# A change to a kernel

A Trainium2 kernel in raw Bass. Each change is traced through the code before it is run; then its result is given, and at the end why.

## The inputs

From the reference program:

~~~python
D_MODEL = 1024
BATCH = 1
SEQ = 512
DEPTH = 1
HG_HEADS = 8
HG_DK = 128
HG_DV = D_MODEL // HG_HEADS
HG_KW = HG_HEADS * HG_DK
HG_VW = HG_HEADS * HG_DV
CHUNK = 64
CV_WIDTH = D_MODEL
CV_GROUPS = 8
CONV_K = 3
PROJ_WIDTHS = (HG_KW, HG_KW, HG_VW, HG_VW, CV_WIDTH, CV_WIDTH, CV_WIDTH, D_MODEL, D_MODEL)
PROJ_W = sum(PROJ_WIDTHS)
SPLIT_IDX = tuple(int(v) for v in np.cumsum(PROJ_WIDTHS)[:-1])
N_KEYS = 128
N_EXPERTS = N_KEYS * N_KEYS
PK_HEADS = 8
PK_DKEY = 256
PK_HALF = PK_DKEY // 2
PK_TOPK = 16
PEER_BLOCK = 128
PLE_DIM = 256
LN_EPS = 1e-5
RMS_EPS = 1e-6
ALPHA = (2.0 * DEPTH) ** 0.25
BETA = (8.0 * DEPTH) ** -0.25
kernel_name = "hybrid_hgrn2_shortconv_peer_deepnorm"
_drawn_inputs = setup_inputs
def setup_inputs(seed: int = 0) -> dict:
    key = jax.random.key(seed)
    ks = jax.random.split(key, 20)
    f32 = jnp.float32
    nrm = lambda k, shape, s: jax.random.normal(k, shape, f32) * s
    return {
        "x": nrm(ks[0], (BATCH, SEQ, D_MODEL), 1.0),
        "p": nrm(ks[1], (DEPTH, BATCH, SEQ, PLE_DIM), 1.0),
        "w_in": nrm(ks[2], (DEPTH, D_MODEL, PROJ_W), D_MODEL ** -0.5),
        "lb_param": nrm(ks[3], (DEPTH + 1, HG_KW), 0.5),
        "hg_norm_g": 1.0 + nrm(ks[4], (DEPTH, HG_VW), 0.02),
        "conv_w": nrm(ks[5], (DEPTH, CONV_K, CV_WIDTH), CONV_K ** -0.5),
        "conv_b": nrm(ks[6], (DEPTH, CV_WIDTH), 0.02),
        "w_branch_a": nrm(ks[7], (DEPTH, HG_VW, D_MODEL), BETA * HG_VW ** -0.5),
        "w_branch_b": nrm(ks[8], (DEPTH, CV_WIDTH, D_MODEL), BETA * CV_WIDTH ** -0.5),
        "w_out": nrm(ks[9], (DEPTH, D_MODEL, D_MODEL), BETA * D_MODEL ** -0.5),
        "ln1_g": 1.0 + nrm(ks[10], (DEPTH, D_MODEL), 0.02),
        "ln1_b": nrm(ks[11], (DEPTH, D_MODEL), 0.02),
        "pk_w_q": nrm(ks[12], (DEPTH, D_MODEL, PK_HEADS * PK_DKEY), D_MODEL ** -0.5),
        "pk_sub_keys": nrm(ks[13], (DEPTH, PK_HEADS, 2, N_KEYS, PK_HALF), PK_HALF ** -0.5),
        "pk_u": nrm(ks[14], (DEPTH, N_EXPERTS, D_MODEL), D_MODEL ** -0.5),
        "pk_v": nrm(ks[15], (DEPTH, N_EXPERTS, D_MODEL), BETA),
        "ln2_g": 1.0 + nrm(ks[16], (DEPTH, D_MODEL), 0.02),
        "ln2_b": nrm(ks[17], (DEPTH, D_MODEL), 0.02),
        "ple_w_gate": nrm(ks[18], (DEPTH, D_MODEL, D_MODEL), D_MODEL ** -0.5),
        "ple_w_proj": nrm(ks[19], (DEPTH, PLE_DIM, D_MODEL), PLE_DIM ** -0.5),
    }
def setup_inputs(seed=0):
    import zlib
    import numpy as np
    out = dict(_drawn_inputs(seed))
    spreads = {}
    factors = {'hg_norm_g': 5.348, 'conv_b': 4.018, 'ln2_g': 3.176, 'ln2_b': 3.194}
    for name, (base, spread) in spreads.items():
        noise = np.random.default_rng([zlib.crc32(name.encode()), seed]).standard_normal(out[name].shape)
        drawn = base * np.exp(spread * noise) if base else spread * noise
        out[name] = __import__('jax').numpy.asarray(drawn.astype(out[name].dtype))
    for name, factor in factors.items():
        out[name] = (out[name] * factor).astype(out[name].dtype)
    return out
~~~

## The kernel

This version passes the check below. Parts that the changes do not touch are left out, as marked.

~~~python
from contextlib import ExitStack
import concourse.bass as bass
import numpy as np
from concourse import mybir
P = 128
F32 = mybir.dt.float32
F32R = mybir.dt.float32r
U32 = mybir.dt.uint32
ALU = mybir.AluOpType
ACT = mybir.ActivationFunctionType
AX_X = mybir.AxisListType.X
CW = 2 * P
def build(nc, x, x_t, p_t, w_a, w_in, vec_cols, w_branch_a, w_branch_b, w_out,
# ... lines 14 to 16 left out
    KT = D // P
# ... lines 18 to 32 left out
    with ctx:
# ... lines 34 to 173 left out
        psum = ctx.enter_context(nc.psum_tensor("psum", [P, 8, 512], F32))
# ... lines 175 to 190 left out
        hi_done, lo_done, unit_done = sem("hi_done"), sem("lo_done"), sem("unit_done")
        f_sig, lnf_done, cum_done = sem("f_sig"), sem("lnf_done"), sem("cum_done")
        mid_done, dif_done = sem("mid_done"), sem("dif_done")
        ep_done, en_done, em_done = sem("ep_done"), sem("en_done"), sem("em_done")
        qe_done, ke_done = sem("qe_done"), sem("ke_done")
        vT_done, sgo_done, ogs_done = sem("vT_done"), sem("sgo_done"), sem("ogs_done")
        ych_done, ycl_done, mixh_done = sem("ych_done"), sem("ycl_done"), sem("mixh_done")
        vtr_done, ktr_done, a_done = sem("vtr_done"), sem("ktr_done"), sem("a_done")
        vtok_done, ktok_done, att_done = sem("vtok_done"), sem("ktok_done"), sem("att_done")
        ds_done, st_done, o_done = sem("ds_done"), sem("st_done"), sem("o_done")
        sqh_done, sql_done = sem("sqh_done"), sem("sql_done")
        sq_done, rms_done, rln_done, rr_done = sem("sq_done"), sem("rms_done"), sem("rln_done"), sem("rr_done")
        on_done, oT_done = sem("on_done"), sem("oT_done")
        pad_done = sem("pad_done")
        cv_step = [sem(f"cv_step{i}") for i in range(2)]
        stored = sem("stored")
        t_done = sem("t_done")
        t_dve, t_act = sem("t_dve"), sem("t_act")
        merged = sem("merged")
        keys_in = sem("keys_in")
        ln1_in = sem("ln1_in")
        ln_step, ln_var, ln_root, ln_rec = sem("ln_step"), sem("ln_var"), sem("ln_root"), sem("ln_rec")
        x1_done = sem("x1_done")
        x1_cur = sem("x1_cur")
        row_in = [sem(f"row_in{i}") for i in range(len(o_uv))]
        dot_done, gelu_done, coef_done = sem("dot_done"), sem("gelu_done"), sem("coef_done")
        diag_done, v_used, v_half = sem("diag_done"), sem("v_used"), sem("v_half")
        tk, exp_done, idx_done = sem("tk"), sem("exp_done"), sem("idx_done")
        rec_done, weight_done = sem("rec_done"), sem("weight_done")
        acc_step = sem("acc_step")
        acc_out = sem("acc_out")
        gate_in, ple_in, ln2_in, p_in = sem("gate_in"), sem("ple_in"), sem("ln2_in"), sem("p_in")
        x2_step, x2_var, x2_root, x2_rec = sem("x2_step"), sem("x2_var"), sem("x2_root"), sem("x2_rec")
        x2_done = sem("x2_done")
        x2_tr, x2T_done = sem("x2_tr"), sem("x2T_done")
        c_mm, c_out = sem("c_mm"), sem("c_out")
        wh_done, wl_done, x2l_done = sem("wh_done"), sem("wl_done"), sem("x2l_done")
        shift_step, half_done, g_sum = sem("shift_step"), sem("half_done"), sem("g_sum")
        g_mm, g_sig, p_mm, fin_step, x3_done = sem("g_mm"), sem("g_sig"), sem("p_mm"), sem("fin_step"), sem("x3_done")
        block = ctx.enter_context(nc.Block())
        TK, TK_DIFF = 25, 17
        STEPS = 15
        def search_rows(i):
            if i == 1:
                return [k // 3 for k in range(STEPS)]
            if i == PKH:
                return [SCORE_ROW[0] + 2 + k // 2 for k in range(STEPS)]
            return [TOPK * (i - 2) + TOPK // 2 + k for k in range(STEPS)]
        UNITS = [(sect, 2 * cp + i) for cp in range(KT // 2) for sect in (6, 5, 4) for i in range(2)]
        UNITS += [(sect, 2 * cp + i) for sect in (7, 8) for cp in range(KT // 2) for i in range(2)]
        UNIT_MM = KT
        QUERY0_ROW = {4: 0, 5: 4, 6: 14, 7: 24}
        X_UNIT = 12
        EARLY = 2
        UNIT_ROW = [[-1] * UNIT_MM] * EARLY
        UNIT_ROW += [[(UNIT_MM * n + i) * 58 // (UNIT_MM * (len(UNITS) - EARLY)) for i in range(UNIT_MM)]
                     for n in range(len(UNITS) - EARLY)]
        UNIT_ROW[EARLY] = [-1] + UNIT_ROW[EARLY][1:]
        UNIT_END = [rows[-1] for rows in UNIT_ROW]
        MERGE_ROW = [58 + n * 23 // 128 for n in range(16 * KT)]
        OUT_ROW = [83 + n * 11 // 96 for n in range(4 * (TB - 1) * KT)]
        NORM_ROW = [None] + [OUT_ROW[-1] + 1 + 2 * b for b in range(1, TB)]
        TURN_ROW = [None] + [NORM_ROW[b] + 3 for b in range(1, TB)]
        Q0 = TURN_ROW[-1] + 2
        QUERY_ROW = [[Q0 + (n * 5 // 16 if h == 0 else 6 + n * 6 // 16 if h == 1 else 17 + 14 * (h - 2) + n * 9 // 16)
                      for n in range(2 * KT)] for h in range(PKH)]
        SCORE_ROW = [QUERY_ROW[h][-1] + 2 for h in range(PKH)]
        SEARCH = [(i, search_rows(i)) for i in range(1, ITEMS)]
# ... lines 259 to 265 stand in the diff
                return k % 2 == 0 if 4 <= k <= 30 else 30 < k <= 104 and k % 3 == 1
            return k % 4 == 0 and 4 <= k <= 30
        SHARED = [r for r in range(ROWS) if shared(r)]
        SHARED_LAG = 1
        JOBS_FIRST = OUT_ROW[-1]
        ACC_ROW = [BLOCK_ROWS * b + t for b, t in enumerate((BLOCK_ROWS - 2, 118, 44, 44))]
        def shared_to(b):
            return len([q for q in SHARED if q < BLOCK_ROWS * (b + 1)])
        def v_count(r):
            return min(r + 1, ROWS - 1) - len([q for q in SHARED if q <= r])
        def v_reader(r):
            if r in SHARED:
                return acc_step, SHARED.index(r) + 1
            return v_used, v_count(r)
        MERGE_UV, QUERY_UV = 6, (7, 8)
        MERGE_R, QUERY_R = BLOCK_ROWS - 2 - 5 * (UV + 1), QUERY_ROW[-1][-1] + 11
        def uv_slots():
            last = {i: i - UV for i in range(UV)}
            slots = []
            for r in range(ROWS):
                if r == MERGE_R:
                    last[MERGE_UV] = r - ROWS
                if r == BLOCK_ROWS:
                    del last[MERGE_UV]
                if r == QUERY_R:
                    for n, i in enumerate(QUERY_UV):
                        last[i] = n - ROWS
                s = min(last, key=last.get)
                last[s] = r
                slots.append(s)
            return slots
        UV_SLOT = uv_slots()
        def row_uv(r):
            return uv[UV_SLOT[r]]
        def row_loaded(r):
            return row_in[UV_SLOT[r]], 16 * UV_SLOT[:r + 1].count(UV_SLOT[r])
        def row_previous(r):
            return max((q for q in range(r) if UV_SLOT[q] == UV_SLOT[r]), default=None)
        FIN_TURN = 5
        FIN_GATE = [8 + n for n in range(2 * KT)]
        FIN_P = [FIN_GATE[-1] + 2 + n for n in range(4)]
        P_BANK = (6, 4)
        LAST_PARTS = [(0, 512), (512, 768), (768, 1024)]
        LAST_BANK = (2, 3, 0)
        C_ROW = [2 * BLOCK_ROWS + 46 + 2 * n for n in range(4 * KT)]
        X1_ROW = BLOCK_ROWS * (TB - 1) + 36
        HI_ROW = [ROWS - 18 + n for n in range(KT)]
        GAIN, BIAS = 3 * HEADS + 4 * KT, 3 * HEADS + 5 * KT
        CONSTS = 12
        STATES = 2 * TB - 3
        wait_regs = {}
        def wait_apart(eng, semaphore, value):
            if not isinstance(value, int):
                if eng not in wait_regs:
                    wait_regs[eng] = eng.alloc_register("wait_value")
                eng.reg_mov(wait_regs[eng], value)
                value = wait_regs[eng]
                eng.wait_ge(consts, CONSTS)
            eng.wait_ge(semaphore, value)
        Q, FZ, IV, OG, CB, CC, CHH, GA, GB = range(9)
        A_UNITS = 4 * HEADS
        def unit_a(h, j):
            return 4 * h + j
        Z_PARTS = [(CHH, 0), (CC, 0), (CB, 0), (CHH, 1), (CC, 1), (CB, 1), (GA, 0), (GA, 1), (GB, 0), (GB, 1)]
        Z_BANK = [0, 1, 2, 0, 1, 2, 0, 1, 2, 0]
        LOADS = [(("a", hp, j), j) for hp in range(HEADS // 2) for j in range(4)]
        LOADS += [(("z", m, i), Z_SLOT[m % 3] + i) for m in range(len(Z_PARTS)) for i in range(2)]
        LOADS += [(("branch0", n, i), (0, 2, 8, 10)[n] + i) for n in range(4) for i in range(2)]
        LOADS += [(("out0", 0, i), 4 + i) for i in range(2)]
        LOADS += [(("unit", n), n) for n in range(2)]
        LOADS += [(("out0", 1, i), 2 + i) for i in range(2)]
        LOADS += [(("query", 0, h), (4, 5, 2)[h % 3]) for h in range(PKH)]
        LOADS += [(("unit", n), n - 2 if n < 4 else (n - 2) % 3) for n in range(2, len(UNITS) // 2)]
        LOADS += [(("merge", m), m % 3) for m in range(8)]
        LOADS += [(("out", c), (c + 2) % 3) for c in range(4)]
        LOADS += [(("query", 1, h), h % 2) for h in range(PKH)]
        SLOT = dict(LOADS)
        def loaded(*name):
            names = [n for n, slot in LOADS if slot == SLOT[name]]
            return raw_in[SLOT[name]], 16 * (names.index(name) + 1)
        def blocks(pc):
            return range(*PIECES[pc])
        USES, BANK = [], []
        def use(bk, *name):
            USES.append(name)
            BANK.append(bk)
        for m in range(len(Z_PARTS)):
            if m == 5:
                use(3, "ut", 0)
                use(6, "cbt", 0)
            if m == 7:
                use(7, "ut", 1)
            if m == 8:
                use(4, "cbt", 1)
            use(Z_BANK[m], "z", m)
        use(5, "branch0", 0)
        use(6, "branch0", 1)
        use(7, "branch0", 2)
        use(4, "branch0", 3)
        for kh in range(2):
            use(5 + kh, "mixt", kh)
        use(7, "out0", 0)
        use(4, "out0", 1)
        UNIT_BANK = (0, 1, 4, 5)
        for n in range(EARLY):
            use(UNIT_BANK[n % 4], "unit", n)
        for kh in range(2):
            use(6 + kh, "turn", 0, 0, kh)
        for h in range(4):
            for i in range(4):
                use(6 + i % 2, "query", 0, h, i)
        for r in range(UNIT_END[-1] + 1):
            for h in range(4, PKH):
                for i in range(4):
                    if r == QUERY0_ROW[h] + 2 * (i // 2):
                        use(6 + i % 2, "query", 0, h, i)
            for n in range(len(UNITS)):
                if r == UNIT_END[n]:
                    use(UNIT_BANK[n % 4], "unit", n)
        rest = [("merge", 1, c, i) for c in range(4) for i in range(4)]
        rest += [("out", 1, c, b) for c in range(4) for b in blocks(1)]
        rest += [("turn", 1, b, kh) for b in blocks(1) for kh in range(2)]
        for n, name in enumerate(rest):
            use(4 + (n + 2) % 4, *name)
        for h in range(PKH):
            for i in range(4):
                use(4 + i % 2, "query", 1, h, i)
        USE = {name: n for n, name in enumerate(USES)}
        def by_vector_engine(u):
            if u[0] == "z":
                return Z_PARTS[u[1]][0] == CC
            if u[0] == "unit":
                return UNITS[u[1]][0] in (CC, CB)
            return u[0] in ("ut", "cbt", "branch0", "mixt", "out0", "merge", "out")
        def bank(r):
            return BANK[r]
        def t_reader(r):
            vector = by_vector_engine(USES[r])
            n = len([u for u in USES[:r + 1] if by_vector_engine(u) == vector])
            return (t_dve if vector else t_act), n
        ZT = len(Z_PARTS)
        TILES = [("z", m) for m in range(ZT)] + [("branch0", 2), ("branch0", 3), ("out0", 0), ("out0", 1)]
        def z_raw(m):
            if m >= ZT:
                return (raw_g[:, 0:2], raw_g[:, 2:4], raw_w[:], raw[:, 2:4])[m - ZT]
            s = Z_SLOT[m % 3]
            return raw_y[:] if s == 6 else raw[:, s:s + 2]
        def z_buf(n):
            return n % ZQ if n < ZQ * ZT else (0, 1, 4, 5)[n % ZQ]
        def z_read(n):
            m, kq = divmod(n, ZQ)
            return (t_done, USE[TILES[m]] + 1) if kq == ZQ - 1 else (zk_done, (ZQ - 1) * m + kq + 1)
        def last_in(bk):
            return max(r for r in range(len(USES)) if bank(r) == bk)
        def chunk_end(m):
            if m < 8:
                return USE["merge", 1, m // 2, 2 * (m % 2) + 1] + 1
            return USE["out", 1, m - 8, TB - 1] + 1
        @block.sync
        def _(sp):
            def load(j, hp):
                src = w_a[j, bass.ds(hp, 1)].rearrange("a p h k n -> p (a h) k n")
                sp.dma_start(raw_a[:, j], src).then_inc(raw_in[j], 16)
            sp.dma_start(raw_a[:, 0, 0], w_a[0, 0, :, 0]).then_inc(first_in[0], 16)
            for i in range(2, len(X_PARTS)):
                a, b = X_PARTS[i]
                sp.dma_start(x_raw[:, a:b, :], x_t[:, a:b, :]).then_inc(xt_in[i], 16)
            sp.dma_start(vecs[:], vec_cols).then_inc(vecs_in, 16)
            for j in range(1, 4):
                sp.dma_start(raw_a[:, j, 0], w_a[j, 0, :, 0]).then_inc(first_in[j], 16)
            for j in range(4):
                sp.dma_start(raw_a[:, j, 1], w_a[j, 0, :, 1]).then_inc(raw_in[j], 16)
            sp.dma_start(x0_sb[:], xf[:, 0, :]).then_inc(x_in[0], 16)
            with sp.Fori(1, HEADS // 2) as hp:
                for j in range(4):
                    wait_apart(sp, lo_done, 8 * hp - 8 + 5 + j)
                    load(j, hp)
            def fetch(src, *name):
                sp.dma_start(slot(SLOT[name]), src).then_inc(raw_in[SLOT[name]], 16)
            for m, (sect, q) in enumerate(Z_PARTS):
                for i in range(2):
                    if m == 0:
                        sp.wait_ge(xl_done, KT)
                    elif m < 3:
                        sp.wait_ge(lo_done, unit_a(HEADS - 1, 2 * (m - 1) + i) + 1)
                    else:
                        sp.wait_ge(zl_done, ZQ * (m - 2))
                    fetch(w_in[sect - CB, 2 * q + i], "z", m, i)
# ... lines 454 to 465 left out
            def unit_fetch(n):
                sect, c = UNITS[2 * n]
                fetch(w_in[sect - CB, c // 2], "unit", n)
# ... lines 469 to 482 left out
            sp.wait_ge(t_done, USE["unit", 1] + 1)
# ... lines 484 to 487 left out
            sp.wait_ge(t_done, USE["unit", 3] + 1)
# ... lines 489 to 497 left out
            for n in range(4, len(UNITS) // 2):
                if n == 4:
                    sp.wait_ge(t_done, USE["query", 0, 5, 1] + 1)
                elif n < 7:
                    sp.wait_ge(t_done, USE["unit", 2 * (n - 3) + 1] + 1)
                else:
                    sp.wait_ge(t_done, USE["unit", 2 * (n - 3) + 1] + 1)
# ... lines 505 to 509 left out
            def tail_fetch(m, src, *name):
                if m < 3:
                    sp.wait_ge(t_done, USE["unit", len(UNITS) - 5 + 2 * m] + 1)
# ... lines 513 to 587 left out
        def _(act):
# ... lines 589 to 678 left out
            def z_out(m):
                sect, q = Z_PARTS[m]
                r = USE["z", m]
                act.wait_ge(t_done, r + 1)
                if sect in (GA, GB):
                    act.wait_ge(oT_done, HEADS)
                    dst, f = (ga_tok if sect == GA else gb_tok)[:, q * HW:(q + 1) * HW], ACT.Sigmoid
                elif sect == CHH:
# ... lines 687 to 742 left out
                act.wait_ge(*t_reader(USE["cbt", q]))
                nc.scalar.activation(yc_hi[:, 4 * q:4 * q + 4, :], ycT[:, 4 * q:4 * q + 4, 0:P], ACT.Copy).then_inc(ych_done, 1)
            def mix_high(kh):
                r = USE["mixt", kh]
                act.wait_ge(t_done, r + 1)
                nc.scalar.activation(mix_hi[:, 4 * kh:4 * kh + 4, :].rearrange("p k t -> p (k t)"), B[bank(r)][:],
                                     ACT.Copy).then_inc(mixh_done, 1)
            def unit_out(n):
                sect, c = UNITS[n]
                r = USE["unit", n]
                act.wait_ge(t_done, r + 1)
                src = B[bank(r)][:, 0:SEQ - P]
                if sect == CHH:
                    if c >= 2:
                        act.wait_ge(cv_step[c % 2], 3 * (c // 2))
                    nc.scalar.activation(u_pad[:, c % 2, 0:2], carry[:, c, :], ACT.Copy).then_inc(pad_done, 1)
                    nc.scalar.activation(u_pad[:, c % 2, 2:], src, ACT.Copy).then_inc(t_act, 1)
                else:
                    t = gaT if sect == GA else gbT
                    nc.scalar.activation(t[:, c, P:], src, ACT.Tanh, scale=0.5).then_inc(t_act, 1)
            def turn_out(pc, b):
                for kh in range(2):
                    r = USE["turn", pc, b, kh]
                    act.wait_ge(t_done, r + 1)
                    dst = x1T0[:, 4 * kh:4 * kh + 4, :] if b == 0 else oT[:, 4 * kh:4 * kh + 4, b * P:(b + 1) * P]
                    nc.scalar.activation(dst, B[bank(r)][:].rearrange("p (k t) -> p k t", t=P), ACT.Copy).then_inc(t_act, 1)
            def query_out(pc, h, parts=range(4)):
                bs = blocks(pc)
                n = P * len(bs)
                for i in parts:
                    r = USE["query", pc, h, i]
                    act.wait_ge(t_done, r + 1)
                    src = B[bank(r)][:, 0:n]
                    o = qhT[pc][:, i, 0:n] if i < 2 else scores[:, i - 2, h, bs[0] * P:bs[0] * P + n]
                    nc.scalar.activation(o, src, ACT.Copy).then_inc(t_act, 1)
            def exps_of(i):
                act.wait_ge(tk, TK * i + TK_DIFF)
                nc.scalar.activation(top_e[:], top_e[:], ACT.Exp, accum_out=e_sum[:, 0:1]).then_inc(exp_done, 1)
            def x_current(b):
                if b == 0:
                    act.wait_ge(x1_done, 1)
                    for bk in (2, 3):
                        act.wait_ge(*t_reader(last_in(bk)))
                else:
                    act.wait_ge(dot_done, BLOCK_ROWS * b)
                for i in range(2):
                    nc.scalar.activation(B[2 + i][:], x_of(b)[:, i * 512:(i + 1) * 512], ACT.Copy).then_inc(x1_cur, 1)
            def root_of(n, var, root, twice=False):
                act.wait_ge(var, n + 1)
                nc.scalar.activation(rstd[:, 0:1], mean_var[:, 1:2], ACT.Sqrt,
                                     bias=eps_ln[:, twice:twice + 1]).then_inc(root, 1)
            def row(r):
                i, j = divmod(r, TOPK)
                act.wait_ge(dot_done, r + 1)
                nc.scalar.activation(gelu[:, r % 4:r % 4 + 1], dots[:, r % 32:r % 32 + 1], ACT.Gelu).then_inc(gelu_done, 1)
                act.wait_ge(gelu_done, r + 1)
                if j == 0:
                    act.wait_ge(weight_done, i + 1)
                nc.scalar.activation(coef[:, r % 8:r % 8 + 1], gelu[:, r % 4:r % 4 + 1], ACT.Copy,
                                     scale=weight[:, i % 2, j:j + 1]).then_inc(coef_done, 1)
                if r in SHARED or r == ROWS - 1:
                    return
                n = v_count(r) - 1
                act.wait_ge(coef_done, r + 1)
                if n >= DR:
                    act.wait_ge(v_used, n - DR + 1)
                nc.scalar.activation(diag[:, n % DR, :], ident[:], ACT.Copy,
                                     scale=coef[:, r % 8:r % 8 + 1]).then_inc(diag_done, 1)
            def tail_row(r):
                for h in range(4, PKH):
                    if r == QUERY0_ROW[h] + 1:
                        query_out(0, h, [0, 1])
# ... lines 815 to 821 stand in the diff
                        root_of(b, ln_var, ln_root, True)
                    if r == TURN_ROW[b] + 1:
                        turn_out(1, b)
                for h in range(PKH):
                    for a in range(2):
                        if r == QUERY_ROW[h][KT * a + KT - 1] + 1:
                            query_out(1, h, [a])
                    if r == SCORE_ROW[h] + 1:
                        query_out(1, h, [2, 3])
            def x2_turn_out(b):
                for kh in range(2):
                    act.wait_ge(x2_tr, 2 * b + kh + 1)
                    nc.scalar.activation(x2T[:, 4 * kh:4 * kh + 4, :].rearrange("p k t -> p (k t)"), B[6 + kh][:],
                                         ACT.Copy).then_inc(x2T_done, 1)
            def c_copy(n):
                act.wait_ge(c_mm, n + 1)
                if n == 0:
                    act.wait_ge(t_done, USE["query", 1, PKH - 1, 1] + 1)
                i = n % 2
                nc.scalar.activation((gain_w, bias_w)[n // 2][:, i * 512:(i + 1) * 512], B[6 + i][:],
                                     ACT.Copy).then_inc(c_out, 1)
            def gate_hi(k):
                if k == 0:
                    act.wait_ge(gate_in, 16)
                    act.wait_ge(tk, TK * (ITEMS - 1) + 10)
                nc.scalar.activation(wg_hi[:, k, :], w_gate[:, k, :], ACT.Copy,
                                     scale=vecs[:, GAIN + k:GAIN + k + 1]).then_inc(wh_done, 1)
            def gate_tanh(b, i):
                act.wait_ge(g_mm, 2 * b + i + 1)
                nc.scalar.activation(gate[:, i * 512:(i + 1) * 512], B[6 + i][:], ACT.Tanh, scale=0.5).then_inc(g_sig, 1)
            for n in range(ZQ * ZT, ZQ * (ZT + 1)):
                zh(n)
            for q in range(2):
                yc_high(q)
            for n in range(ZQ * (ZT + 1), ZQ * (ZT + 3)):
                zh(n)
            for kh in range(2):
                mix_high(kh)
            for n in range(ZQ * (ZT + 3), ZQ * (ZT + 4)):
                zh(n)
            root_of(0, ln_var, ln_root)
            for n in range(EARLY):
                unit_out(n)
            turn_out(0, 0)
            query_out(0, 0)
            query_out(0, 1)
            exps_of(0)
            x_current(0)
            query_out(0, 2)
            query_out(0, 3)
            for r in range(ROWS):
                row(r)
                if r % BLOCK_ROWS == BLOCK_ROWS - 1 and r < ROWS - 1:
                    x_current(r // BLOCK_ROWS + 1)
                for i, rows in SEARCH:
                    if r == rows[9] + (i > 1):
                        exps_of(i)
                tail_row(r)
                b, k = divmod(r - BLOCK_ROWS, BLOCK_ROWS)
                if b >= 0:
                    if k == 2:
                        root_of(b, x2_var, x2_root)
                    if k == FIN_TURN + 1:
                        x2_turn_out(b)
                    if k == FIN_GATE[-1] + 1:
                        gate_tanh(b, 0)
                        gate_tanh(b, 1)
# ... lines 889 to 903 left out
        def _(dve):
# ... lines 905 to 1099 left out
            def conv_in(n):
                c = UNITS[n][1]
                r = USE["unit", n]
                u, step = u_pad[:, c % 2], cv_step[c % 2]
                dve.wait_ge(t_done, r + 1)
                dve.wait_ge(*t_reader(USE["unit", n - 2]))
# ... lines 1106 to 1115 left out
            def conv_out(n):
                c = UNITS[n][1]
                r = USE["unit", n]
# ... lines 1119 to 1121 left out
            def merge(pc, c, i):
# ... lines 1123 to 1128 left out
                if i == 0 and c == 0:
                    dve.wait_ge(*t_reader(USE["unit", len(UNITS) - 1]))
# ... lines 1131 to 1305 left out
                r = ROWS - 1
                dve.wait_ge(stored, 16 * (TB - 1))
                dve.wait_ge(coef_done, ROWS)
                for i in range(2):
                    d = slice(i * 512, (i + 1) * 512)
                    if i == 0:
                        dve.wait_ge(v_half, TB)
                    else:
                        dve.wait_ge(v_used, v_count(r))
                    V.scalar_tensor_tensor(out=x2[:, d], in0=row_uv(r)[:, D + i * 512:D + (i + 1) * 512],
                                           scalar=coef[:, r % 8:r % 8 + 1], in1=B[i][:],
                                           op0=ALU.mult, op1=ALU.add).then_inc(acc_out, 1)
            def last_norm():
                n = TB - 1
                norm_stats(x2[:], x2_step, (acc_out, 2 * n + 1))
                for kh in range(2):
                    dve.wait_ge(x2T_done, 2 * n + kh + 1)
                    V.tensor_tensor(x2T_lo[:, 4 * kh:4 * kh + 4, :].rearrange("p k t -> p (k t)"), B[6 + kh][:],
                                    x2T_hi[:, 4 * kh:4 * kh + 4, :].rearrange("p k t -> p (k t)").bitcast(F32),
                                    ALU.subtract).then_inc(x2l_done, 1)
                dve.wait_ge(x2_step, 3 * n + 2)
                V.bn_aggr(mean_var[:], stats[:].rearrange("p a s -> p (a s)")).then_inc(x2_var, 1)
                dve.wait_ge(x2_root, n + 1)
                dve.wait_ge(c_out, 4)
                V.tensor_scalar(bias_w[:], bias_w[:], rstd[:, 0:1], None, ALU.mult).then_inc(shift_step, 1)
                dve.wait_ge(shift_step, 1)
                V.scalar_tensor_tensor(out=gain_w[:], in0=gain_w[:], scalar=mean_var[:, 0:1], in1=bias_w[:],
                                       op0=ALU.mult, op1=ALU.subtract).then_inc(shift_step, 1)
                V.reciprocal(rstd[:, 1:2], rstd[:, 0:1]).then_inc(x2_rec, 1)
                dve.wait_ge(x2_rec, n + 1)
                V.tensor_scalar(half_rstd[:], rstd[:, 1:2], 0.5, None, ALU.mult).then_inc(half_done, 1)
            def last_shift(i):
                d0, d1 = LAST_PARTS[i]
                dve.wait_ge(g_mm, 2 * (TB - 1) + i + 1)
                dve.wait_ge(shift_step, 2)
                V.tensor_tensor(gate[:, d0:d1], B[LAST_BANK[i]][:, 0:d1 - d0], gain_w[:, d0:d1],
                                ALU.subtract).then_inc(g_sum, 1)
            def last_x():
                n = TB - 1
                dve.wait_ge(x2_tr, 2 * n + 2)
                V.scalar_tensor_tensor(out=x2[:], in0=x2[:], scalar=mean_var[:, 0:1], in1=ln2[0],
                                       op0=ALU.subtract, op1=ALU.mult).then_inc(x2_step, 1)
                norm_shift(n, x2[:], ln2[1], x2_step, x2_rec, x2_done)
            def last_gate(i):
                d0, d1 = LAST_PARTS[i]
                n = 2 * (TB - 1)
                dve.wait_ge(g_sig, n + i + 1)
                dve.wait_ge(p_mm, n + d0 // 512 + 1)
                pb = B[P_BANK[1] + d0 // 512][:, d0 % 512:d0 % 512 + d1 - d0]
                V.scalar_tensor_tensor(out=gate[:, d0:d1], in0=gate[:, d0:d1], scalar=1.0, in1=pb,
                                       op0=ALU.add, op1=ALU.mult).then_inc(fin_step, 1)
                dve.wait_ge(fin_step, n + i + 1)
                dve.wait_ge(x2_done, TB)
                V.scalar_tensor_tensor(out=x2[:, d0:d1], in0=gate[:, d0:d1], scalar=0.5, in1=x2[:, d0:d1],
                                       op0=ALU.mult, op1=ALU.add).then_inc(x3_done, 1)
            def fin_gate(b, i):
                d = slice(i * 512, (i + 1) * 512)
                dve.wait_ge(g_sig, 2 * b + i + 1)
                dve.wait_ge(p_mm, 2 * b + i + 1)
                pb = P_BANK[0] + i
                V.scalar_tensor_tensor(out=gate[:, d], in0=gate[:, d], scalar=1.0, in1=B[pb][:],
                                       op0=ALU.add, op1=ALU.mult).then_inc(fin_step, 1)
            def fin_add(b):
                dve.wait_ge(fin_step, 2 * b + 2)
                V.scalar_tensor_tensor(out=x2[:], in0=gate[:], scalar=0.5, in1=x2[:],
                                       op0=ALU.mult, op1=ALU.add).then_inc(x3_done, 1)
            def tail_row(r):
# ... lines 1373 to 1389 stand in the diff
                        norm1_stats(b)
                    if r == NORM_ROW[b] + 1:
                        norm1_scale(b)
                    if r == NORM_ROW[b] + 2:
                        norm1_shift(b)
            for q in range(2):
                yc_low(q)
            zl(40)
            zl(41)
            mix0(0)
            zl(42)
            zl(43)
            mix0(1)
            for n in range(44, 48):
                zl(n)
            mix0(2)
            zl(48)
            zl(49)
            mix0(3)
            zl(50)
            mix_low(0)
            zl(51)
            mix_low(1)
            for n in range(52, 56):
                zl(n)
            for q in range(2):
                residual0(q)
            norm1_stats(0)
            norm1_scale(0)
            norm1_shift(0)
            for k in range(STEPS):
                search(0, k)
            for r in range(ROWS):
                dot(r)
                b, k = divmod(r - BLOCK_ROWS, BLOCK_ROWS)
                if b >= 0 and k == 0:
                    fin_sum(b)
                if b >= 0 and k == 1:
                    fin_stats(b)
                if b >= 0 and k == 2:
                    fin_scale(b)
                if b >= 0 and k == 4:
                    fin_shift(b)
                if r - SHARED_LAG in SHARED:
                    sum_v(r - SHARED_LAG)
                for i, rows in SEARCH:
                    for k2 in range(STEPS):
                        if rows[k2] == r:
                            search(i, k2)
                tail_row(r)
                if b >= 0:
                    for i in range(2):
                        if k == FIN_P[2 * i + 1] + 1:
                            fin_gate(b, i)
                    if k == FIN_P[3] + 2:
                        fin_add(b)
                if r == X1_ROW:
                    add_x1()
                if r - 1 in HI_ROW:
                    gate_lo(HI_ROW.index(r - 1))
            last_sum()
            last_norm()
            last_shift(0)
            last_x()
            last_shift(1)
            last_gate(0)
            last_gate(1)
# ... lines 1457 to 1459 left out
        def _(pe):
# ... lines 1461 to 1476 left out
            def unit(n, s, bk):
# ... lines 1478 to 1528 left out
            def head(h, s):
# ... lines 1530 to 1535 left out
                else:
                    unit(unit_a(h, 0), 0, 0)
# ... lines 1538 to 1540 left out
                unit(unit_a(h, 1), 1, 1)
# ... lines 1542 to 1544 left out
                unit(unit_a(h, 2), 0, 2)
# ... lines 1546 to 1548 left out
                unit(unit_a(h, 3), 1, 3)
# ... lines 1550 to 1617 left out
            def unit_mm(n, k):
                r = USE["unit", n]
                if k == 0:
                    if n == 0:
                        pe.wait_ge(xT_in, 16)
                    pe.wait_ge(*loaded("unit", n // 2))
                    t_free(r)
                half = n % 2
                last = T.matmul(B[bank(r)][:, 0:SEQ - P], slot(SLOT["unit", n // 2])[:, k, half * P:half * P + P],
# ... lines 1627 to 1629 left out
            def merge(pc, c, i, ks=range(KT)):
# ... lines 1631 to 1636 left out
                for k in ks:
                    if k == 0:
                        pe.wait_ge(*loaded("merge", 2 * c + ab))
                        if c == 0 and i == 2:
                            pe.wait_ge(*t_reader(USE["unit", UNITS.index((CB, KT - 1))]))
# ... lines 1642 to 1707 left out
                pe.wait_ge(*row_loaded(r))
                for i in range(2):
                    last = T.matmul(B[i][:], diag[:, n % DR, :], row_uv(r)[:, D + i * 512:D + (i + 1) * 512],
                                    start=(r in FIRST), stop=last_of_block, skip_group_check=True)
                    if last_of_block and i == 0:
                        last.then_inc(v_half, 1)
                last.then_inc(v_used, 1)
            def add_acc(b):
                pe.wait_ge(acc_step, shared_to(b) + (b == TB - 1))
                for i in range(2):
                    T.matmul(B[i][:].rearrange("p (k t) -> p k t", t=P), ident[:], acc[:, 4 * i:4 * i + 4, :],
                             start=False, stop=False, skip_group_check=True)
            def x2_turn(b):
                for kh in range(2):
                    if b < TB - 1:
                        pe.wait_ge(x2_done, b + 1)
                    else:
                        pe.wait_ge(acc_out, 2 * b + kh + 1)
                    if b == 2:
                        pe.wait_ge(c_out, 4)
                    if b == 0:
                        pe.wait_ge(*t_reader(last_in(6 + kh)))
                    else:
                        pe.wait_ge(fin_step, 2 * b)
                    for k in range(4):
                        last = T.transpose(B[6 + kh][:, k * P:(k + 1) * P],
                                           x2[:, (4 * kh + k) * P:(4 * kh + k + 1) * P], ident[:])
                    last.then_inc(x2_tr, 1)
            def c_matmul(n):
                g, k = divmod(n, KT)
                w, i = divmod(g, 2)
                if k == 0:
                    if g == 0:
                        pe.wait_ge(fin_step, 4)
                    if g >= 2:
                        pe.wait_ge(c_out, g - 1)
                col = (GAIN, BIAS)[w] + k
                last = T.matmul(B[6 + i][:], vecs[:, col:col + 1].to_broadcast([P, P]), w_gate[:, k, i * 512:(i + 1) * 512],
                                start=(k == 0), stop=(k == KT - 1), skip_group_check=True)
                if k == KT - 1:
                    last.then_inc(c_mm, 1)
            def gate_mm(b, n):
                i, k = divmod(n, KT)
                if n == 0:
                    pe.wait_ge(x2T_done, 2 * b + 2)
                    if b == 0:
                        pe.wait_ge(gate_in, 16)
                last = T.matmul(B[6 + i][:], x2T[:, k, :], w_gate[:, k, i * 512:(i + 1) * 512],
                                start=(k == 0), stop=(k == KT - 1), skip_group_check=True)
                if k == KT - 1:
                    last.then_inc(g_mm, 1)
            def proj_mm(b, n):
                i, k = divmod(n, PLE // P)
                if n == 0:
                    pe.wait_ge(p_in, 16 * b + 16)
                    if b == 0:
                        pe.wait_ge(ple_in, 16)
                if k == 0 and b < TB - 1:
                    pe.wait_ge(g_sig, 2 * b + i + 1)
                if k == 0 and b == TB - 1:
                    pe.wait_ge(*t_reader(last_in(4 + i)))
                last = T.matmul(B[P_BANK[b == TB - 1] + i][:], pT[:, k, :], w_ple[:, k, i * 512:(i + 1) * 512],
                                start=(k == 0), stop=(k == PLE // P - 1), skip_group_check=True)
                if k == PLE // P - 1:
                    last.then_inc(p_mm, 1)
            def tail_row(r):
                for h in range(4, PKH):
                    if r == QUERY0_ROW[h]:
                        query(0, h, 0)
                        query(0, h, 1)
                    if r == QUERY0_ROW[h] + 2:
                        score(0, h)
                for n in range(len(UNITS)):
                    for i in range(UNIT_MM):
                        if r == UNIT_ROW[n][i]:
                            unit_mm(n, i)
                for n, t in enumerate(MERGE_ROW):
                    if r == t:
                        merge(1, n // (4 * KT), n // KT % 4, [n % KT])
                for n, t in enumerate(OUT_ROW):
                    if r == t:
                        m = n // KT
                        out_chunk(1, m // (TB - 1), 1 + m % (TB - 1), [n % KT])
                for b in range(1, TB):
                    if r == TURN_ROW[b]:
                        turn_x(1, b)
                for h in range(PKH):
                    for n, t in enumerate(QUERY_ROW[h]):
                        if r == t:
                            query(1, h, n // KT, [n % KT])
                    if r == SCORE_ROW[h]:
                        score(1, h)
            z_tile(0)
            turn(HEADS - 1, 1)
            z_tile(1)
            intra(HEADS - 1)
            z_tile(2)
            inter(HEADS - 1, 1)
            z_tile(3)
            mean_square(HEADS - 1)
            z_tile(4)
            turn_tok(u_tok, t_reader(USE["z", 1]), "ut", 0)
            turn_tok(cb_tok, t_reader(USE["z", 2]), "cbt", 0)
            z_tile(5)
            z_tile(6)
            turn_tok(u_tok, t_reader(USE["z", 4]), "ut", 1)
            z_tile(7)
            turn_tok(cb_tok, t_reader(USE["z", 5]), "cbt", 1)
            z_tile(8)
            z_tile(9)
            for n in range(4):
                branch0(n)
            mix_turn(0)
            for i in range(2):
                unit_mm(0, i)
            mix_turn(1)
            for i in range(2, 7):
                unit_mm(0, i)
            for q in range(2):
                out0(q)
            unit_mm(0, 7)
            for i in range(UNIT_MM):
                unit_mm(1, i)
            turn_x(0, 0)
            unit_mm(EARLY, 0)
            for h in range(4):
                query(0, h, 0)
                query(0, h, 1)
                score(0, h)
            for r in range(ROWS):
                if r <= JOBS_FIRST:
                    tail_row(r)
                    if r > 0 and r - 1 not in SHARED:
                        sum_v(r - 1)
                if JOBS_FIRST <= r < ROWS - 1 and r not in SHARED:
                    sum_v(r)
                if r in ACC_ROW:
                    add_acc(ACC_ROW.index(r))
                if r > JOBS_FIRST:
                    tail_row(r)
                b, k = divmod(r - BLOCK_ROWS, BLOCK_ROWS)
# ... lines 1849 to 1921 left out
~~~

## The check

Each version is built for the chip and then run in the instruction-level simulator with its race detector on. The run must end, and the outputs must be finite and agree with the reference within bounds. A version can fail by a data race, a semaphore race, a deadlock, NaN or inf, wrong values, a read of memory that it has not written, or a refusal by the build. The simulator fills memory that was never written with NaN and refuses most reads of bytes that still belong to an earlier tile. The race detector takes semaphore waits and drains, with what follows from them, as order. Queue order serves between TensorE's matmuls and transposes, except in the row-tile case below; on another engine it does not order a compute instruction's write after an earlier compute instruction's read, whatever the distance. It also counts as data races, when nothing orders them, two engines on one PSUM bank and 32-partition quadrant, reads included; two matmuls from different row tiles of one tiling mode into one bank and quadrant; and two Pool instructions in which different Q7 cores both read or both write the same 16 partitions, the cores being counted from each operand's start partition. A wait on an engine's compute instruction covers its earlier compute instructions. Most reads of SBUF or PSUM bytes last written under another tensor's name are refused, padding included.

## Change 1, to the kernel above

~~~diff
--- before.py
+++ after.py
@@ -259,7 +259,7 @@
         def shared(r):
             b, k = divmod(r, BLOCK_ROWS)
             if b == 0:
-                if r <= OUT_ROW[-1]:
+                if r <= OUT_ROW[-1] + 3:
                     return True
                 return r % 3 == 1 and 106 <= r <= 120
             if b == 1:
@@ -815,7 +815,7 @@
                     if r == QUERY0_ROW[h] + 3:
                         query_out(0, h, [2, 3])
                 for n in range(len(UNITS)):
-                    if n >= EARLY and r == UNIT_END[n] + 1 and not by_vector_engine(("unit", n)):
+                    if n >= EARLY and r == UNIT_END[n] + 2 and not by_vector_engine(("unit", n)):
                         unit_out(n)
                 for b in range(1, TB):
                     if r == NORM_ROW[b] + 1:
@@ -1373,17 +1373,17 @@
                 for n, (sect, c) in enumerate(UNITS):
                     if sect == CC:
                         for j in (1, 0):
-                            if r == UNIT_END[n] + 3 - j:
+                            if r == UNIT_END[n] + 4 - j:
                                 conv_tap(n, j)
-                    if sect == CC and r == UNIT_END[n] + 1:
+                    if sect == CC and r == UNIT_END[n] + 2:
                         conv_in(n)
-                    if sect == CB and r == UNIT_END[n] + 1:
+                    if sect == CB and r == UNIT_END[n] + 2:
                         conv_out(n)
                 for n in range(16):
-                    if r == MERGE_ROW[KT * n + KT - 1] + 2:
+                    if r == MERGE_ROW[KT * n + KT - 1] + 3:
                         merge(1, n // 4, n % 4)
                 for n in range(4 * (TB - 1)):
-                    if r == OUT_ROW[KT * n + KT - 1] + 2:
+                    if r == OUT_ROW[KT * n + KT - 1] + 3:
                         residual(1, n // (TB - 1), 1 + n % (TB - 1))
                 for b in range(1, TB):
                     if r == NORM_ROW[b]:
~~~

### Trace

1. The hunks.
 - `shared(r)` for block 0: the bound goes from `OUT_ROW[-1]` to `OUT_ROW[-1] + 3`. This moves rows between DVE `sum_v` into `acc` (`acc_step`) and PE `sum_v` into banks 0 and 1 (`v_used`, `diag` ring).
 - ACT `tail_row`: `unit_out(n)` moves from `UNIT_END[n] + 1` to `+ 2`. It reads unit banks 0, 1, 4, 5, writes `u_pad`, `gaT`, `gbT`, and increments `t_act`.
 - DVE `tail_row`: `conv_in`, `conv_tap`, `conv_out`, `merge` and `residual` each move one row later (`t_dve`, `cv_step`).

2. Shared rows. `OUT_ROW[-1]` is 83 + 95*11//96 = 93, so rows 0..96 are now shared instead of 0..93. `JOBS_FIRST` stays 93.
 - PE row 93 runs no sum, rows 94..96 are skipped by `r not in SHARED`, and row 97 is the first PE sum.
 - `v_count`, `v_reader` and `shared_to` are all computed from `SHARED`, so they follow. `add_acc(0)` comes at row 126, after the last shared row of the block (118) has been summed at DVE row 119.
 - `FIRST` is in left-out lines, so whether it follows `SHARED` cannot be read off. Nothing is concluded from it.

3. Residual and norm: does `norm1_stats(1)` overtake a residual?
 - `NORM_ROW[1]` = 93 + 1 + 2 = 96. The last residual (n = 11) is now at 93 + 3 = 96.
 - In the DVE `tail_row` the residual loop stands before the norm loop, so the order within row 96 is kept.
 - Block 1's last chunk, n = 9, is at `OUT_ROW[79] + 3` = 92 + 3 = 95. Closed.

4. Out banks: can PE and DVE block each other? Out use m takes the bank of use m-4.
 - m = 4 starts at PE row 86; use 0 is read at DVE row 83 + 3 = 86.
 - m = 8 starts at row 90; use 4 is read at 87 + 3 = 90.
 - m = 11 starts at row 93; use 7 is read at 90 + 3 = 93.
 - PE waits for the same DVE row, and from PE the residual there needs only a use finished about three rows before. There is no cycle.
 - The last merge is read at DVE row 80 + 3 = 83, the row where `out_chunk` begins. That also resolves.

5. Convolution. `UNITS` runs (6,0),(6,1),(5,0),(5,1),(4,0),(4,1),(6,2)...
 - For a CC unit n, the steps come at END+2, +3 and +4. The CB unit n+2 ends about three rows later and is read at about END+5. The order is unchanged.
 - `unit_out` for c >= 2 waits `cv_step[c % 2]` at `3 * (c // 2)`. Those steps belong to unit n-4, whose last tap is at `UNIT_END[n-4] + 4`, before `UNIT_END[n] + 2`. Closed, no deadlock.

6. ACT order against the counts. `t_reader(r)` returns a count of uses in `USES` order: `n = len([u for u in USES[:r + 1] if by_vector_engine(u) == vector])`. It names the right instruction only if ACT issues its copies in `USES` order.
 - `USES` places a late query at PE row `QUERY0_ROW[h] + 2 * (i // 2)` and a unit at `UNIT_END[n]`, queries first in a row.
 - ACT reads queries at PE row + 1 (`QUERY0_ROW[h] + 1` and `+ 3`), also first in its `tail_row`. Units were at `UNIT_END + 1`, which matches. Now they are at `+ 2`.
 - Question: is there an ACT unit with `UNIT_END[n] = e` and a query at PE row e + 1? In `USES` the unit would come first, while on ACT both fall in row e + 2 with the query first.

7. The candidates. Query rows are 0, 2, 4, 6, 14, 16, 24, 26, so e must be -1, 1, 3, 5, 13, 15, 23 or 25. The ACT units after `EARLY` in this range are the CHH ones, with `UNIT_END[n] = (8(n-2)+7)*58//304`.
 - n = 6: 39*58//304 = 7. n = 7: 8. n = 12: 87*58//304 = 16. n = 13: 18.
 - n = 18: 135*58//304 = 7830//304 = 25. n = 19: 27.
 - GA units begin at 34, past all queries.
 - Unit 18 hits e = 25, with queries (0,7,2) and (0,7,3) at PE row 26.

8. Row 27 on ACT. `r == QUERY0_ROW[h] + 3` gives 24 + 3 = 27, so `query_out(0, 7, [2, 3])` runs first. Then `UNIT_END[18] + 2` = 27 runs `unit_out(18)`.
 - `USES` holds unit 18, then query (0,7,2), then (0,7,3). Let unit 18's count be N.
 - The increments are now: N by query (0,7,2), N+1 by query (0,7,3), N+2 by unit 18's copy.
 - A wait on `t_reader(USE["unit", 18])` therefore passes two copies early.

9. Who waits on it?
 - `conv_in(20)` on DVE waits `t_reader(USE["unit", 18])` before reading `u_pad`. It runs at row 28 + 2 = 30. Earlier in that row `sum_v(29)` consumes the coefficient of shared row 29. Its body is left out, but a wait there on `coef_done` at 30 would cover ACT row 27. This reader is probably saved.
 - PE: unit 22 has bank `UNIT_BANK[22 % 4]` = 4, and unit 18 has `UNIT_BANK[2]` = 4. No other use takes bank 4 between them, since late queries use 6 and 7. `unit_mm(22, 0)` is at row 160*58//304 = 30 and calls `t_free(r)`. Its body is left out, but the `t_act`/`t_dve` counts exist to supply this bank release.

10. Does another wait order PE's write after ACT's read of unit 18?
 - `score(0, 7)` at PE row 26 needs ACT copies from row 25 only.
 - Units 20 and 21 reuse the banks of units 16 and 17, read by DVE at rows 24 and 26; that carries ACT order no further than row 25 or 26.
 - The weights of units 22 and 23 are fetched after `t_done` of unit 17, a PE event.
 - PE does no `sum_v` in shared rows, so no coefficient wait helps.
 - The bound is N, met by query (0,7,2). After it ACT still has the second query copy, the pad copy and then `src = B[bank(r)][:, 0:SEQ - P]` from bank 4.
 - The matmul of unit 22 into bank 4 is thus unordered with that read. The Trainium skill's PSUM page says TensorE and ScalarE on one bank and quadrant at once collide and that hardware does not arbitrate.

11. Weighing. Steps 2 to 5 close on printed lines, apart from `FIRST`. The permuted `t_act` order for unit 18 is fixed by constants and leaves PE's write of bank 4 for unit 22 unordered with ACT's read. The query copies now ahead of unit 18's wait for `score(0, 7)`, which by step 10 needs ACT copies from row 25 only, so the counts should still arrive and likely no hang follows. The forecast is a data race on PSUM bank 4, found by the detector before any values are compared.

Verdict before the run: it fails with a data race (chance of passing: 6 in 100).

### Result

The version failed with a data race.

~~~text
PsumBankConflict: PSUM bank conflict (core 0): PE WRITE(psum) and the earlier Activation READ(psum) both use PSUM bank 4, partitions 0-31, and nothing orders them: the earlier instruction is Activation instruction #333 and engine PE is only synchronized with Activation instructions through #330.
Prior Instruction I-3226 : ACT Activation out=[dt.float32@u_pad_109_set+2:[[772, 128], [1, 384]]] in=[dt.float32@psum_set+2048:[[4096, 128], [1, 384]], 0, 1, 0] func=ActivationFunctionType.Copy  update:S[t_act]++1
Current Instruction I-12253 :  PE Matmult wait:S[t_act]>=47 out=[dt.float32@psum_set+2048:[[4096, 128], [1, 384]]] in=[dt.float32@xT_57_set+128:[[4096, 128], [1, 384]], dt.float32@raw_58_set:[[8192, 128], [1, 128]]] start_tensor_calc=True stop_tensor_calc=False tile_size=(128, 128) tile_position=(0, 0) 
~~~

## Trying a fix

Steps 6 to 10 found this: `t_act>=47` is the count for unit 18, but query (0,7,2) now makes increment 47. That is Activation #330; unit 18's copy, #333, may still be reading bank 4 when PE writes. A repair must restore `USES` order on ACT.

~~~diff
--- before.py
+++ after.py
@@ -810,4 +810,7 @@
                                      scale=coef[:, r % 8:r % 8 + 1]).then_inc(diag_done, 1)
             def tail_row(r):
+                for n in range(len(UNITS)):
+                    if n >= EARLY and r == UNIT_END[n] + 2 and not by_vector_engine(("unit", n)):
+                        unit_out(n)
                 for h in range(4, PKH):
                     if r == QUERY0_ROW[h] + 1:
@@ -815,7 +818,4 @@
                     if r == QUERY0_ROW[h] + 3:
                         query_out(0, h, [2, 3])
-                for n in range(len(UNITS)):
-                    if n >= EARLY and r == UNIT_END[n] + 2 and not by_vector_engine(("unit", n)):
-                        unit_out(n)
                 for b in range(1, TB):
                     if r == NORM_ROW[b] + 1:
~~~

A unit ending at e and a query at PE row q share an ACT row only when q = e + 1, where `USES` puts the unit first; the swapped loops now do too. In other rows the order already agrees. Unit 18 then makes increment 47 and its wait on `cv_step` is met by DVE row 23, so no cycle arises. The remaining risk is a fault hidden later, around `FIRST` and shared rows 94 to 96; it is the smaller weight. Chance of passing: 85 in 100.

The patched version passed the check.

The pass confirms that issuing the units first in an ACT row is enough, and leaves no sign in the simulator of the `FIRST` fault that the forecast feared. The patched version was not run on a chip. The patch cures the fault: only ACT row 27 changes its order, no wait is added, and all the delayed reads and added shared rows stay. The cost is that the two query copies there now follow unit 18's copies.

The "must" before the patch is too strong: a `t_reader` that counted the copies in the order in which ACT issues them would also name unit 18's copy; that repair was not run. That the wait on `cv_step` is met by DVE row 23 rests on left-out lines, where the increments stand; the run shows only that no deadlock arose.

## Why change 1 failed

The rule, from the check: two engines on one PSUM bank and quadrant need an order. A `t_reader` wait gives it when the awaited count is not reached before the copy it stands for, which holds while ACT issues its copies in `USES` order.

Before the change, late queries and units both lagged PE by one row, and both lists put queries first within a row, so the orders agreed.

A chip is exposed too: by the Trainium skill's PSUM page, such an overlap raises `PSUM_COLLISION` and can corrupt data. Whether timing makes them overlap was not run.

The trace in hindsight. Steps 6 to 8 decided the case and hold: the copy order on ACT against the order in `USES`, the hit at e = 25, and the two-count slip. Step 9 carried it to unit 22 and bank 4, and step 10 weighed the other waits.

Step 9 inferred the bank release from the left-out `t_free`; the `t_act` wait on the matmul in the message bears that out. Its "probably saved" for `conv_in(20)` rested on the left-out `sum_v`, as did part of step 10; the run did not test that reading by itself. Step 11 claims too much in saying that steps 2 to 5 close on printed lines apart from `FIRST`: step 4 also rests on the left-out body of `residual`, and step 5 on the left-out increments of `cv_step`. The patched version keeps the new shared rows and later reads and passes, so in the simulator the doubt about `FIRST` is settled and the closings of steps 2 to 5 are borne out.

To carry over. When a change moves only some of the instructions that one semaphore counts, while the awaited counts come from a listed order, merge the row schedules by hand and check that no awaited count is reached before the instruction it stands for.
